# A change to a kernel

A Trainium2 kernel in raw Bass. Each change is traced through the code before it is run; then its result is given, and at the end why.

## The inputs

From the reference program:

~~~python
D_MODEL = 1024
BATCH = 1
SEQ = 256
DEPTH = 1
DEC_BATCH = 8
DEC_SEQ = 4
PAST_LEN = 1024
PAGE_SIZE = 128
ATTN_WIDTH = D_MODEL // 2
SSM_WIDTH = D_MODEL - ATTN_WIDTH
HEAD_DIM = 64
N_HEADS = ATTN_WIDTH // HEAD_DIM
DILATED_GROUPS = ((128, 1), (512, 4), (2048, 16))
MAX_WINDOW = max(w for w, _ in DILATED_GROUPS)
SSM_GROUP = 16
N_SSM_GROUPS = SSM_WIDTH // SSM_GROUP
SSM_STATE = 64
MIX_IN = 3 * ATTN_WIDTH + SSM_WIDTH
N_EXPERTS = 32
TOP_K = 4
D_FF = D_MODEL
SWIGLU_LIMIT = 7.0
SWIGLU_ALPHA = 1.702
MOE_BLOCK = 128
RMS_EPS = 1e-5
NEG_INF = -1e30
kernel_name = "hymba_dilated_s5_moe_step"
~~~

The reference program's inputs, by name, type and shape:

~~~text
x_prompt: float32 [1, 256, 1024]
x_sample: float32 [8, 4, 1024]
cache_k: float32 [1, 8, 1024, 8, 64]
cache_v: float32 [1, 8, 1024, 8, 64]
state_ssm_re: float32 [1, 8, 32, 64]
state_ssm_im: float32 [1, 8, 32, 64]
norm_mix_g: float32 [1, 1024]
w_in: float32 [1, 1024, 2048]
attn_out_norm_g: float32 [1, 512]
ssm_a_re: float32 [1, 32, 64]
ssm_a_im: float32 [1, 32, 64]
ssm_log_dt: float32 [1, 32]
ssm_b_re: float32 [1, 32, 64, 16]
ssm_b_im: float32 [1, 32, 64, 16]
ssm_c_re: float32 [1, 32, 16, 64]
ssm_c_im: float32 [1, 32, 16, 64]
ssm_d: float32 [1, 32, 16]
w_glu: float32 [1, 512, 512]
b_glu: float32 [1, 512]
ssm_out_norm_g: float32 [1, 512]
w_out: float32 [1, 1024, 1024]
norm_ffn_g: float32 [1, 1024]
w_router: float32 [1, 1024, 32]
b_router: float32 [1, 32]
w_moe1: float32 [1, 32, 1024, 2048]
b_moe1: float32 [1, 32, 2048]
w_moe2: float32 [1, 32, 1024, 1024]
b_moe2: float32 [1, 32, 1024]
norm_final_g: float32 [1024]
~~~

## The kernel

This version passes the check below. Parts that the changes do not touch are left out, as marked.

~~~python
from contextlib import ExitStack
import numpy as np
import concourse.bass as bass
from concourse import mybir
F32 = mybir.dt.float32
I32 = mybir.dt.int32
U32 = mybir.dt.uint32
ALU = mybir.AluOpType
ACT = mybir.ActivationFunctionType
AX = mybir.AxisListType.X
P = 128
D = 1024
J = D // P
SEQ, NB, NSEQ = 256, 8, 4
NS = NB * NSEQ
NTOK = SEQ + NS
TILES = [(0, P), (P, P), (SEQ, NS)]
# ... lines 18 to 21 left out
NEXP, TOPK, DFF = 32, 4, 1024
CAP = 32
NQ = D // (P // CAP)
CHUNKS = -(-NTOK // CAP)
# ... lines 26 to 37 left out
NPIECE = 12
NSLOT = 20
TURNS = 5
C_ID, C_GM, C_TRI, C_BP, C_BS, C_IOTA, C_QM = 0, 128, 256, 384, 768, 1600, 1984
C_STACK = 2048
C_TIE, C_PLACE, C_COL = 2080, 2112, 2144
# ... lines 44 to 64 left out
        at = C_BS + 512 + 160 * half
        c[:, at:at + P] = window_bias(qpos - (16 * (r % 32) + r // 32)[None, :])
        s = np.arange(NS)[None, :]
        same = (half * 4 + p // 8 % 4) == s // NSEQ
# ... lines 69 to 80 left out
def places():
    spread = sorted(range(NEXP - FIXED), key=lambda i: int(format(i + 1, "05b")[::-1], 2))
    rank = list(range(NEXP))
# ... lines 84 to 86 left out
def decoder_step(nc, I, O):
    with ExitStack() as ctx:
# ... lines 89 to 108 left out
        ident = con[:, C_ID:C_ID + P]
        tri = con[:, C_TRI:C_TRI + P]
        iota = con[:, C_IOTA:C_IOTA + 384]
        gmask = con[:, C_GM:C_GM + P]
        qmask = con[:, C_QM:C_QM + NB * 8].rearrange("p (b k) -> p b k", b=NB)
        stack = con[:, C_STACK:C_STACK + NEXP]
# ... lines 115 to 123 left out
        at = [3072]
# ... lines 125 to 127 left out
        sel = moe_buf(3 * CAP).rearrange("p (t s) -> p t s", t=3)
        selg = moe_buf(3 * P).rearrange("p (t q s) -> p t q s", t=3, s=CAP)
        pick = moe_buf(CAP)
        xs = moe_buf(NQ)
        xe = moe_buf(NQ).rearrange("p (m c) -> p m c", c=P)
# ... lines 133 to 138 left out
        posm = moe_buf(NEXP * 3).rearrange("p (e t) -> p e t", e=NEXP)
        gate = moe_buf(NEXP * 3).rearrange("p (e t) -> p e t", e=NEXP)
# ... lines 141 to 154 left out
        g_last = kvr_flat[:, 2048:2048 + D]
# ... lines 156 to 186 left out
        ssm_p = mixer[:, 4 * NTOK:4 * NTOK + 1024].rearrange("p (m i r t) -> p m i r t", m=2, i=2, r=2)
# ... lines 188 to 197 left out
        ones = sb("ones", [P, P])
# ... lines 199 to 201 left out
        sums = uni[:, 5760:6336].rearrange("p (a t) -> p a t", a=2)
        lgT = uni[:, 4608:4608 + NTOK]
        kvb = kvg.rearrange("p (b t) -> p b t", b=4)
        st = sb("st", [P, 96])
        gT = sb("gT", [3 * NEXP, P])
        rt_s = routing[:, 0:576].rearrange("p (t k e) -> p t k e", t=3, k=6)
        top = low_buf(3 * 32).rearrange("p (t k) -> p t k", t=3)
        tidx = sb("tidx", [P, 3, 8], U32)
        oh = routing[:, 576:960].rearrange("p (t k e) -> p t k e", t=3, k=TOPK)
        cnt = sb("cnt", [P, NEXP], I32)
        blk_n = sb("blk_n", [P, NEXP], I32)
        nblk = sb("nblk", [P, 2, NEXP])
        names_o = sb("names_o", [P, NEXP], I32)
        put = oh[0:NEXP, 0, :, :]
        rank = st[0:NEXP, 80:84]
        tie_row, place_row = con[0:NEXP, C_TIE:C_TIE + NEXP], con[0:NEXP, C_PLACE:C_PLACE + NEXP]
        tie_col, name_col = con[0:NEXP, C_COL:C_COL + 1], con[0:NEXP, C_COL + 1:C_COL + 2]
        ps = ctx.enter_context(nc.psum_tensor("ps", [P, 8, 512], F32))
        names = """x con prm win0 win1 wglu wout late gff kload0 kload1 vload0 vload1 vload2 vload3 out ss ms
# ... lines 221 to 223 left out
            wo_ps x2 ss3 ms3 rt3 hs3 h hT_ps lg rout gates posps cntr gT_ps gT chain_v chain_p
            gex ysv b2 etab_p etab_v gmx con_rest sc osel o_ev yfin
            sel selg pick gath xs xeT_ps xe hid glin sgm swc midr selT_ps selT mt_ps mt out_ps y comb
            w_used init blks dec""".split()
        S = {n: sem("s_" + n) for n in names}
        s_w = [sem(f"s_w{k}") for k in range(NSLOT)]
        NPRM = 11
        def bc(ap, shape):
            return ap.broadcast_to(shape)
# ... lines 233 to 236 left out
        def angles(pair, r):
            return bc(e_tab[:, r, 2 * pair:2 * pair + 2, :].unsqueeze(2), [P, 2, 2, HALF])
# ... lines 239 to 241 left out
        def slot(turn, k):
            return slots[(NPIECE * turn + k) % NSLOT]
        def landed(turn, k):
            return s_w[(NPIECE * turn + k) % NSLOT]
        def loads(turn, k):
            return 16 * ((NPIECE * turn + k) // NSLOT + 1)
        def piece(e, k):
            if k < 8:
                src = I["w_moe1"][0, bass.ds(e, 1), :, :].rearrange("a (q c m) (g n) -> (a c) q m g n", q=4, m=2, g=2)
                return src[:, k // 2, k % 2]
            src = I["w_moe2"][0, bass.ds(e, 1), :, :].rearrange("a (q c m) n -> (a c) q m n", q=4, m=2)
# ... lines 253 to 259 stand in the diff
                count = eng.value_load(cnt[0:1, bass.ds(e, 1)], min_val=1, max_val=NTOK)
                name = expert_at(eng, e) if named else None
                with eng.Fori(0, 2 * CAP, CAP) as p:
                    with eng.If(count > p):
                        with eng.Fori(p, 2 * p + CAP, CAP) as o:
                            with eng.If(count > 2 * o - p):
                                with eng.Fori(2 * o - p, 6 * o - 4 * p + CAP, CAP) as c:
                                    with eng.If(count > c):
                                        n = eng.snap(done, min_val=0, max_val=NEXP * CHUNKS)
                                        first = nc.s_assert_within(c, 0, CHUNKS * CAP - CAP, skip_runtime_bounds_check_because="p, o, c of the three loops give 0; 1, 2; 3 to 8 times CAP")
                                        block_of(n, turn, name, before, first)
                                        eng.reg_add(done, done, 1)
# ... lines 272 to 277 stand in the diff
        @block.sync
        def _(sp):
            sp.dma_start(x[:, 0:2, :], I["x_prompt"][0].rearrange("(t p) d -> p t d", p=P)).then_inc(S["x"], 16)
            sp.dma_start(x[0:NS, 2, :], I["x_sample"].rearrange("b t d -> (b t) d")).then_inc(S["x"], 16)
            sp.dma_start(con[:, 0:2 * P], I["con"][:, 0:2 * P]).then_inc(S["con"], 16)
            def small(dst, src):
                sp.dma_start(dst, src).then_inc(S["prm"], 16)
            def late(dst, src):
                sp.dma_start(dst, src).then_inc(S["late"], 16)
            wv = I["w_in"][0].rearrange("(p j) (g n) -> p g j n", j=J, g=4)
            with nc.allow_non_contiguous_dma(reason="parameters of a few hundred words"):
# ... lines 289 to 304 left out
                late(bro[:, :], I["b_router"].broadcast_to([P, NEXP]))
# ... lines 306 to 341 left out
            for a, nm in enumerate("kv"):
                sp.dma_start(O[nm + "_p"].rearrange("a b (t p) h e -> p (a b t) (h e)", p=P), kv_rows[:, a, 0:2, :]).then_inc(S["out"], 16)
                sp.dma_start(O[nm + "_s"].rearrange("a b t h e -> (a b t) (h e)"), kv_rows[0:NS, a, 2, :]).then_inc(S["out"], 16)
# ... lines 345 to 350 left out
            sp.dma_start(g_row, I["norm_ffn_g"].broadcast_to([P, D])).then_inc(S["gff"], 16)
            def fill(n):
                turn, k = divmod(n, NPIECE)
                sp.dma_start(slots[n], piece(turn, k)).then_inc(landed(turn, k), 16)
# ... lines 355 to 358 left out
            for t in range(3):
                sp.dma_start(b2_rows[NEXP * t:NEXP * t + NEXP, :], I["b_moe2"][0]).then_inc(S["b2"], 16)
            sp.wait_ge(S["osel"], 1)
            fill(9)
            fill(10)
            sp.wait_ge(S["glu_ps"], 4)
            fill(11)
            sp.wait_ge(S["wo_ps"], 3)
            for q in range(4):
                sp.dma_start(b1_rows[32 * q:32 * q + 32, :].rearrange("p (g n) -> p g n", g=2),
                             I["b_moe1"][0].rearrange("e (g q n) -> e q g n", g=2, q=4)[:, q]).then_inc(S["b2"], 16)
            for n in range(12, 18):
                fill(n)
            sp.wait_ge(S["lgT"], 1)
# ... lines 373 to 381 stand in the diff
                if k < NPIECE - 1:
                    sp.wait_ge(S["w_used"], ahead * (NPIECE - 1) + (k + 1))
                else:
                    sp.wait_ge(S["out_ps"], ahead + 1)
                later, k2 = divmod(k + NSLOT, NPIECE)
                sp.dma_start(slot(turn, k), piece(following[later - 1], k2)).then_inc(landed(turn, k), 16)
            whole, rest = divmod(NEXP * NPIECE - NSLOT, NPIECE)
            def blocks_ahead(e):
                return sp.value_load(blk_n[0:1, bass.ds(e, 1)], min_val=0, max_val=NEXP * CHUNKS)
            sp.wait_ge(S["blks"], 1)
            with sp.Fori(0, whole // TURNS) as g:
                for turn in range(TURNS):
                    e = g * TURNS + turn
                    ahead = blocks_ahead(e)
                    following = [expert_at(sp, e + 1), expert_at(sp, e + 2)]
                    for k in range(NPIECE):
                        refill(turn, following, k, ahead)
            for turn in range(whole % TURNS + 1):
                e = whole // TURNS * TURNS + turn
                ahead = blocks_ahead(e)
# ... lines 402 to 407 stand in the diff
            sp.wait_ge(S["yfin"], 3)
            for q in range(4):
                sp.dma_start(O["y_s"].rearrange("b t d -> (b t) d")[:, NQ * q:NQ * q + NQ], y_quarter[32 * q:32 * q + 32, :]).then_inc(S["out"], 16)
            sp.wait_ge(S["out"], 16 * 14)
        @block.gpsimd
        def _(pool):
            chain = [0]
            def link(ins):
                chain[0] += 1
                ins.then_inc(S["chain_p"], 1)
                pool.wait_ge(S["chain_p"], chain[0])
            tt = pool.tensor_tensor
            pool.memset(rt_s[:, :, :, :], 0.0)
            pool.memset(top[:, :, :], 0.0)
            pool.memset(tidx[:, :, :], 0).then_inc(S["zero"], 1)
            pool.wait_ge(S["exps"], 1)
            link(pool.tensor_copy(e_tab[:, 0, :, 0:1], prm[:, PA_C, :].unsqueeze(2)))
            link(pool.tensor_copy(e_tab[:, 1, :, 0:1], prm[:, PA_S, :].unsqueeze(2)))
            for level in range(4):
                m = 1 << level
                re, im = e_tab[:, 0, :, 0:m], e_tab[:, 1, :, 0:m]
                cr = bc(e_tab[:, 0, :, m - 1:m], [P, NI, m])
                ci = bc(e_tab[:, 1, :, m - 1:m], [P, NI, m])
# ... lines 431 to 441 left out
            ar, ai = (bc(prm[:, n, :].unsqueeze(2), [P, NI, NB]) for n in (PA_AR, PA_AI))
# ... lines 443 to 458 left out
            for pair in range(NPAIR):
                if pair == 3:
                    pool.wait_ge(S["proj_ev"], 8)
                    pool.wait_ge(S["con_rest"], 16)
                    for c in range(4):
                        q = qkvu[:, c, SEQ:].rearrange("p (b t) -> p b t", t=NSEQ).unsqueeze(2)
                        ins = tt(qz[:, c].rearrange("p b (k t) -> p b k t", t=NSEQ), bc(q, [P, NB, 8, NSEQ]),
                                 bc(qmask.unsqueeze(3), [P, NB, 8, NSEQ]), ALU.mult)
# ... lines 467 to 491 left out
            pool.memset(selg, 0.0).then_inc(S["selg"], 1)
            pool.memset(posm, -1.0)
            pool.memset(gate, 0.0).then_inc(S["swc"], 1)
            pool.memset(xs, 0.0).then_inc(S["zero"], 1)
        @block.scalar
        def _(act):
# ... lines 498 to 506 left out
            def features_out(j):
                act.wait_ge(S["xT_ps"], j + 1)
                A(accT[:, j, :], ps[:, 4 + j % 4, 0:NTOK], ACT.Copy, scale=gmx[:, j:j + 1]).then_inc(S["xT_a"], 1)
# ... lines 510 to 532 left out
            for n, c in enumerate([12, 13, 14, 15] + list(range(12))):
                if n == 3:
                    act.wait_ge(S["bT_ps"], 1)
                    A(bT[:, :, :], ps[:, 0:2, :], ACT.Copy).then_inc(S["bT"], 1)
                act.wait_ge(S["proj"], n + 1)
                A(qkvu[:, c, :], ps[:, 4 + n % 2, 0:NTOK], ACT.Copy).then_inc(S["proj_ev"], 1)
# ... lines 539 to 542 left out
                if n == 4:
                    act.wait_ge(S["bus_ps"], 1)
                    A(bus.rearrange("p (k n c) -> p n k c", k=4, n=4), ps[:, 0:4, 0:256].rearrange("p n (k c) -> p n k c", k=4), ACT.Copy).then_inc(S["bus"], 1)
            decays(7)
            act.wait_ge(S["proj_ev"], 16)
            A(kT1[:, :, P:P + NS], qkvu[:, 4:8, SEQ:], ACT.Copy).then_inc(S["kown"], 1)
            for n in range(6):
                a, t = divmod(n, 3)
                rows = TILES[t][1]
                act.wait_ge(S["kvr_ps"], n + 1)
                A(kv_rows[0:rows, a, t, :], ps[0:rows, 4 + n % 2, :], ACT.Copy).then_inc(S["kvr"], 1)
            def key_tile(n):
# ... lines 555 to 557 left out
                A(keys_to(n), ps[:, 4 + n % 2, :].rearrange("p (c n) -> p c n", c=4), ACT.Copy).then_inc(S["ktA"], 1)
# ... lines 559 to 570 left out
            def prompt_out(hh):
                act.wait_ge(S["pt_ps"], hh + 1)
                A(ptb[:, hh % 2, :], ps[:, 6 + hh % 2, 0:3 * P], ACT.Copy).then_inc(S["pt"], 1)
            def probs_out(half):
                act.wait_ge(S["pts_ps"], half + 1)
                A(p_T[:, 0:512], ps[:, 0, :], ACT.Copy)
                A(p_T[:, 512:640], ps[:, 1, 0:P], ACT.Copy)
                A(p_T[0:NS, 640:768], ps[0:NS, 1, P:2 * P], ACT.Copy).then_inc(S["pts"], 1)
            def rows_of(half):
                act.wait_ge(S["pv"], half + 1)
                A(o_s[half], ps[:, 2, :], ACT.Copy).then_inc(S["o_ev"], 1)
# ... lines 582 to 609 left out
            A(st_out[0:NI, 0:2, :], ps[0:NI, 1, 0:2 * P].rearrange("p (r n) -> p r n", r=2), ACT.Copy)
            A(st_out[:, 2:4, :], ps[:, 1, 2 * P:4 * P].rearrange("p (r n) -> p r n", r=2), ACT.Copy).then_inc(S["sto"], 1)
            for b in range(4):
                act.wait_ge(S["glu_ps"], b + 1)
                A(kvb[:, b, :], ps[:, 4 + b, 0:NTOK], ACT.Sigmoid, bias=bgl[:, b:b + 1]).then_inc(S["glu"], 1)
# ... lines 615 to 621 left out
            def early_out(jj):
                act.wait_ge(S["hT_ps"], jj + 1)
                A(accT[:, 2 * jj:2 * jj + 2, 0:P], pairs(jj)[:, :, 0:P], ACT.Copy)
                A(accT[:, 2 * jj:2 * jj + 2, SEQ:], pairs(jj)[:, :, P:P + NS], ACT.Copy).then_inc(S["xT_a"], 1)
# ... lines 626 to 634 left out
                A(st[:, 51 + t:52 + t], st[:, 51 + t:52 + t], ACT.Sqrt).then_inc(S["rt3"], 1)
            early_out(2)
            early_out(3)
            act.wait_ge(S["hT_ps"], 5)
            A(accT[:, 0:4, P:2 * P], ps[:, 4, :].rearrange("p (a n) -> p a n", a=4), ACT.Copy).then_inc(S["xT_a"], 1)
            act.wait_ge(S["hT_ps"], 6)
            act.wait_ge(S["hs3"], 1)
            for t, (_, n) in enumerate(TILES):
                ins = A(h[0:n, t, :], h[0:n, t, :], ACT.Copy, scale=st[0:n, 54 + t:55 + t])
            ins.then_inc(S["hs3"], 1)
# ... lines 645 to 652 stand in the diff
                act.wait_ge(S["selT_ps"], n + 1)
                A(selT, ps[:, 5, 0:3 * P], ACT.Copy).then_inc(S["selT"], 1)
                act.wait_ge(S["out_ps"], n + 1)
                A(y, ps[:, 7, 0:NQ], ACT.Copy).then_inc(S["y"], 1)
            act.wait_ge(S["cntr"], 1)
            total = run_experts(act, act_pass)
            A(st[:, 93:94], st[:, 94:95], ACT.Sqrt)
            act.wait_ge(S["comb"], 3 + 1)
            A(sig, ps[:, 4, 0:NQ], ACT.Square, accum_out=st[:, 62:63]).then_inc(S["ss"], 1)
            act.wait_ge(S["comb"], 3 + 3)
            for t in range(2):
                ins = A(h[:, t, :].rearrange("p (q n) -> p q n", q=4), ps[:, 0:4, NQ * t:NQ * t + NQ], ACT.Square, accum_out=st[:, 60 + t:61 + t])
# ... lines 665 to 668 left out
        def _(dve):
            chain = [0]
            def link(ins):
                chain[0] += 1
                ins.then_inc(S["chain_v"], 1)
                dve.wait_ge(S["chain_v"], chain[0])
            tt, ts, stt = dve.tensor_tensor, dve.tensor_scalar, dve.scalar_tensor_tensor
            dve.memset(ones[:, :], 1.0)
# ... lines 677 to 679 left out
            ts(st[:, 3:6], st[:, 0:3], 1.0 / D, EPS, ALU.mult, ALU.add).then_inc(S["ms"], 1)
            dve.wait_ge(S["rt"], 1)
            link(dve.reciprocal(st[:, 6:9], st[:, 3:6]))
            for t, (_, n) in enumerate(TILES):
                ins = ts(xn[0:n, t, :], x[0:n, t, :], st[0:n, 6 + t:7 + t], None, ALU.mult)
# ... lines 685 to 687 left out
            dtb = bc(ld[0:NI, 0:2].unsqueeze(2), [NI, 2, 64])
# ... lines 689 to 691 left out
            def features_out(j):
                dve.wait_ge(S["xT_ps"], j + 1)
                ts(accT[:, j, :], ps[:, 4 + j % 4, 0:NTOK], gmx[:, j:j + 1], None, ALU.mult).then_inc(S["xT_d"], 1)
# ... lines 695 to 699 left out
            link(ts(prm[:, 11, :], prm[:, PA_TH, :], TWO_PI / 4, None, ALU.add))
# ... lines 701 to 703 left out
            link(ts(kk, two, 1.0 / TWO_PI, ROUND, ALU.mult, ALU.add))
            link(ts(kk, kk, -ROUND, None, ALU.add))
            link(stt(two, kk, -TP_HI, two, ALU.mult, ALU.add))
            link(stt(two, kk, -TP_LO, two, ALU.mult, ALU.add))
            ts(two, two, PI_IN, -PI_IN, ALU.min, ALU.max).then_inc(S["red"], 1)
# ... lines 709 to 713 left out
            gm4 = bc(gmask.unsqueeze(1), [P, 4, P])
            tt(cT[:, 0, :].rearrange("p (b n) -> p b n", b=4), ps[:, 2, :].rearrange("p (b n) -> p b n", b=4), gm4, ALU.mult)
            stt(cT[:, 1, :].rearrange("p (b n) -> p b n", b=4), ps[:, 3, :].rearrange("p (b n) -> p b n", b=4), -1.0, gm4, ALU.mult, ALU.mult).then_inc(S["xn"], 1)
# ... lines 717 to 720 left out
            ts(q(15), q(PA_AR), -1.0, None, ALU.add)
# ... lines 722 to 741 left out
            for g in range(2):
                rows = slice(64 * g, 64 * g + 64)
# ... lines 744 to 771 left out
            for pair in range(NPAIR):
# ... lines 773 to 796 left out
                for k in range(2):
                    first = by_half[:, 1, k, :, 0]
# ... lines 799 to 801 left out
                if pair % 2 and pair >= 3:
                    blk = pair // 2 - 1
                    dve.wait_ge(S["yps"], 2 * (blk + 1))
                    stt(yS[:, blk, 0:SEQ], qkvu[:, 12 + blk, 0:SEQ], dsk[:, blk:blk + 1], ps[:, 2 + blk % 2, 0:SEQ], ALU.mult, ALU.add).then_inc(S["yS_ready"], 1)
            dve.wait_ge(S["yps"], NPAIR)
            stt(yS[:, 3, 0:SEQ], qkvu[:, 15, 0:SEQ], dsk[:, 3:4], ps[:, 3, 0:SEQ], ALU.mult, ALU.add).then_inc(S["yS_ready"], 1)
            def pair_out(hp):
                dve.wait_ge(S["o_ps"], 2 * hp + 2)
                dve.tensor_copy(aT[:, hp, 0:SEQ], ps[:, 3, 0:SEQ]).then_inc(S["aT"], 1)
            def prompt_maxima(hh):
# ... lines 812 to 816 left out
                ts(st[:, 12 + 2 * b:14 + 2 * b], st[:, 10:12], -1.0, None, ALU.mult).then_inc(S["nm"], 1)
            def prompt_normalise(hh):
# ... lines 819 to 822 left out
                ts(prb[:, b, P:], prb[:, b, P:], st[:, 21 + 2 * b:22 + 2 * b], None, ALU.mult).then_inc(S["pn"], 1)
            def sample_maxima(half):
# ... lines 825 to 831 left out
                ts(st[:, 73:74], st[:, 72:73], -1.0, None, ALU.mult).then_inc(S["nms"], 1)
            def sample_normalise(half):
                dve.wait_ge(S["exs"], half + 1)
                link(dve.reciprocal(st[:, 75:76], st[:, 74:75]))
                ts(p_s[half], p_s[half], st[:, 75:76], None, ALU.mult).then_inc(S["pns"], 1)
# ... lines 837 to 882 left out
            for half in range(2):
                for g in range(2):
                    rows = slice(64 * g, 64 * g + 64)
                    dst = aT[rows, :, SEQ + 16 * half:SEQ + 16 * half + 16].rearrange("p c (b t) -> p c b t", t=NSEQ)
                    dve.tensor_copy(dst, sel_o[rows, half, :, :, g, :]).then_inc(S["aTs"], 1)
            dve.wait_ge(S["sqA"], 1)
            dve.wait_ge(S["aTs"], 4)
            tt(aT[:, :, :], aT[:, :, :], bc(gat.unsqueeze(2), [P, 4, NTOK]), ALU.mult).then_inc(S["mixa"], 1)
            dve.tensor_reduce(sums[:, 0, :], sqa.rearrange("p b t -> p t b"), AX, ALU.add)
            for b in range(4):
                dve.wait_ge(S["glu"], b + 1)
                link(tt(sqs[:, b, :], yS[:, b, :], kvb[:, b, :], ALU.mult))
                stt(kvb[:, b, :], yS[:, b, :], gss[:, b:b + 1], kvb[:, b, :], ALU.mult, ALU.mult).then_inc(S["mix"], 1)
            link(tt(sqs, sqs, sqs, ALU.mult))
            dve.tensor_reduce(sums[:, 1, :], sqs.rearrange("p b t -> p t b"), AX, ALU.add).then_inc(S["sq"], 1)
            dve.wait_ge(S["ssq"], 1)
            for t, (_, n) in enumerate(TILES):
                ins = ts(st[0:n, 36 + 2 * t:38 + 2 * t], ps[0:n, 5, 2 * t:2 * t + 2], 1.0 / 512, EPS, ALU.mult, ALU.add)
# ... lines 901 to 903 left out
            for k, t in enumerate(SERVED):
                n = TILES[t][1]
                dve.wait_ge(S["wo_ps"], k + 1)
                if t == 2:
                    for a in range(2):
                        for c in range(2):
                            q = 64 * a + 32 * c
                            xv = x[0:n, t, 512 * c:512 * c + 512]
                            ins = stt(xv, ps[q:q + n, 4, :], st[0:n, 42 + 2 * t + a:43 + 2 * t + a], xv, ALU.mult, ALU.add)
# ... lines 913 to 915 left out
                else:
                    b0 = 4 * t
                    xv = x[0:n, t, :].rearrange("p (a n) -> p a n", a=2)
                    link(stt(xv, ps[0:n, b0:b0 + 2, :], st[0:n, 42 + 2 * t:43 + 2 * t], xv, ALU.mult, ALU.add))
                    stt(xv, ps[0:n, b0 + 2:b0 + 4, :], st[0:n, 43 + 2 * t:44 + 2 * t], xv, ALU.mult, ALU.add).then_inc(S["x2"], 1)
                if k == 0:
                    dve.wait_ge(S["gff"], 16)
# ... lines 923 to 926 left out
                ts(st[:, 51 + t:52 + t], st[:, 48 + t:49 + t], 1.0 / D, EPS, ALU.mult, ALU.add).then_inc(S["ms3"], 1)
                dve.wait_ge(S["rt3"], k + 1)
                ins = dve.reciprocal(st[:, 54 + t:55 + t], st[:, 51 + t:52 + t])
            ins.then_inc(S["hs3"], 1)
            dve.wait_ge(S["hs3"], 1)
# ... lines 932 to 934 left out
            dve.tensor_copy(lgT, ps[:, 5, 0:NTOK]).then_inc(S["lgs"], 1)
            dve.wait_ge(S["zero"], 3)
            dve.wait_ge(S["lg"], 1)
            lg, masks, es = rt_s[:, :, 0, :], rt_s[:, :, 1, :], rt_s[:, :, 2, :]
            for t, (_, n) in enumerate(TILES):
                ins = stt(lg[0:n, t, :], ps[0:n, 6, 32 * t:32 * t + 32], st[0:n, 54 + t:55 + t], bro[0:n, :], ALU.mult, ALU.add)
            link(ins)
            for t, (_, n) in enumerate(TILES):
                ins = dve.max(top[0:n, t, 0:8], lg[0:n, t, :])
            link(ins)
            for t, (_, n) in enumerate(TILES):
                ins = dve.max_index(tidx[0:n, t, :], top[0:n, t, 0:8], lg[0:n, t, :])
            link(ins)
            link(dve.tensor_copy(top[:, :, 16:20], tidx[:, :, 0:4]))
            tt(es, lg, bc(top[:, :, 0:1], [P, 3, NEXP]), ALU.subtract).then_inc(S["rout"], 1)
            o1 = oh
            link(tt(o1, bc(iota[:, 0:NEXP].unsqueeze(1).unsqueeze(1), [P, 3, TOPK, NEXP]), bc(top[:, :, 16:20].unsqueeze(3), [P, 3, TOPK, NEXP]), ALU.is_equal))
            dve.tensor_reduce(masks, o1.rearrange("p t k e -> p t e k"), AX, ALU.add).then_inc(S["mask"], 1)
            dve.wait_ge(S["mask"], 1)
            dve.wait_ge(S["gex"], 1)
# ... lines 955 to 988 stand in the diff
            ts(blk_n[:, :], nblk[:, 1, :], -1.0, None, ALU.add).then_inc(S["blks"], 1)
            def gating(n):
                dve.wait_ge(S["hid"], n)
                ts(glu_b, ps[:, 5, 0:NQ], LIMIT, None, ALU.min).then_inc(S["glin"], 1)
                ts(lin, ps[:, 5, NQ:2 * NQ], LIMIT, -LIMIT, ALU.min, ALU.max).then_inc(S["swc"], 1)
                dve.wait_ge(S["glin"], n)
                dve.wait_ge(S["swc"], n * 2)
                stt(lin, lin, 1.0, glu_b, ALU.add, ALU.mult).then_inc(S["swc"], 1)
                dve.wait_ge(S["swc"], n * 2 + 1)
                dve.wait_ge(S["sgm"], n)
# ... lines 999 to 1023 stand in the diff
            gating(total)
            dve.memset(st[:, 91:92], 0.0).then_inc(S["pick"], 1)
            dve.memset(st[:, 92:93], 0.0).then_inc(S["xs"], 1)
            dve.wait_ge(S["ss"], 3)
            ts(st[:, 63:65], st[:, 60:62], 1.0 / D, EPS, ALU.mult, ALU.add)
            dve.wait_ge(S["ssq"], 2)
            ts(st[:, 65:66], ps[:, 5, 0:1], 1.0 / D, EPS, ALU.mult, ALU.add).then_inc(S["ms"], 1)
            dve.wait_ge(S["rt"], 3)
            dve.wait_ge(S["gff"], 16 * 6)
            dve.reciprocal(st[:, 66:69], st[:, 63:66]).then_inc(S["ms"], 1)
            dve.wait_ge(S["ms"], 4)
            for t in range(2):
                by_quarter = lambda rows: rows.rearrange("p (q n) -> p q n", q=4)
                stt(by_quarter(x[:, t, :]), ps[:, 0:4, NQ * t:NQ * t + NQ], st[:, 66 + t:67 + t], by_quarter(g_last), ALU.mult, ALU.mult).then_inc(S["yfin"], 1)
            stt(y_quarter, ps[:, 4, 0:NQ], st[:, 68:69], g_quarter, ALU.mult, ALU.mult).then_inc(S["yfin"], 1)
        @block.tensor
        def _(pe):
            mm, tp = pe.matmul, pe.transpose
            pe.wait_ge(S["con"], 16)
            pe.wait_ge(S["xn"], 1)
            def features(j):
                if j >= 4:
                    pe.wait_ge(S["xT_a"] if j % 2 else S["xT_d"], j // 2 - 1)
                for t, (t0, n) in enumerate(TILES):
                    ins = tp(ps[:, 4 + j % 4, t0:t0 + n], xn[0:n, t, j::J], ident[0:n, 0:n])
# ... lines 1049 to 1053 left out
            for a, src in enumerate((par[0:NI, 0:P], par[0:NI, P:2 * P], st_out[0:NI, 0, :], st_out[0:NI, 1, :])):
                ins = tp(ps[:, 0, NI * a:NI * a + NI], src, ident[0:NI, 0:NI])
# ... lines 1056 to 1058 left out
            for r in range(2):
                for b in range(4):
                    tp(ps[:, 2 + r, P * b:P * b + P], cnat[:, r, b, :], ident)
                ins = tp(ps[:, 1, P * r:P * r + P], h0row[:, r, :], ident)
            ins.then_inc(S["prmT"], 1)
            blocks = [12, 13, 14, 15] + list(range(12))
            def project(n):
# ... lines 1066 to 1074 left out
                for j in range(J):
                    ins = mm(ps[:, 4 + n % 2, 0:NTOK], w_in[:, c // 4, j, P * (c % 4):P * (c % 4) + P], accT[:, j, :],
# ... lines 1077 to 1081 left out
            for r in range(2):
                for b in range(4):
                    ins = tp(ps[:, r, P * b:P * b + P], xb[:, r, P * b:P * b + P], ident)
# ... lines 1085 to 1088 left out
            def bu(pair):
                if pair >= 1:
                    pe.wait_ge(S["bu_used"], pair)
                for r in range(2):
                    for i in (2 * pair, 2 * pair + 1):
                        rows, blk = slice(32 * (i % 4), 32 * (i % 4) + 32), i // 4
                        ins = mm(ps[:, 6 + i % 2, SEQ * r:SEQ * r + SEQ], bT[rows, r, P * blk:P * blk + P], qkvu[rows, 12 + blk, 0:SEQ], start=True, stop=True)
                ins.then_inc(S["bu"], 1)
            def bu_samples():
                for i in range(NI):
                    rows, blk = slice(32 * (i % 4), 32 * (i % 4) + 32), i // 4
# ... lines 1100 to 1117 left out
            def kv_tokens(n):
                a, t = divmod(n, 3)
                t0, rows = TILES[t]
# ... lines 1121 to 1144 left out
            def scores(b):
# ... lines 1146 to 1154 left out
                for hp in range(4):
                    ins = mm(ps[32 * hp:32 * hp + 32, 1, 0:P + NS], qz[:, hp, b, :], kT1[:, hp, :], start=(b % 4 == 0), stop=(b % 4 == 3),
                             skip_group_check=True)
                ins.then_inc(S["sc"], 1)
            def probs(half):
# ... lines 1160 to 1163 left out
                mm(ps[0:NS, 1, P:2 * P], p_s[half][:, 640:672], by_batch, start=True, stop=True).then_inc(S["pts_ps"], 1)
# ... lines 1165 to 1206 left out
            def prompt_scores(hh):
                b, hp, rows = hh % 2, hh // 2, slice(64 * (hh % 2), 64 * (hh % 2) + 64)
# ... lines 1209 to 1211 left out
                mm(ps[:, 6 + b, P:3 * P], qkvu[rows, hp, P:SEQ], qkvu[rows, 4 + hp, 0:SEQ], start=True, stop=True).then_inc(S["s_ps"], 1)
            def prompt_transposes(hh):
# ... lines 1214 to 1217 left out
                tp(ps[:, 6 + b, 2 * P:3 * P], prb[:, b, 2 * P:3 * P], ident).then_inc(S["pt_ps"], 1)
            def prompt_values(hh):
                b, hp, rows = hh % 2, hh // 2, slice(64 * (hh % 2), 64 * (hh % 2) + 64)
# ... lines 1221 to 1226 left out
                mm(ps[rows, 3, P:SEQ], kv_rows[:, 1, 1, 64 * hh:64 * hh + 64], ptb[:, b, SEQ:], start=False, stop=True, skip_group_check=True).then_inc(S["o_ps"], 1)
# ... lines 1228 to 1282 left out
            for kb in range(4):
                pe.wait_ge(S["mix"], kb + 1)
                for a, src in enumerate((aT, kvb)):
                    for c in range(2):
                        q = 64 * a + 32 * c
                        ins = mm(ps[q:q + 32, 4, :], src[:, kb, SEQ:], w_out[:, 4 * a + kb, 512 * c:512 * c + 512],
                                 start=(kb == 0), stop=(kb == 3), skip_group_check=True)
            ins.then_inc(S["wo_ps"], 1)
            def mixed_rows(t, a):
                t0, src = TILES[t][0], (aT, kvb)[a]
                for kb in range(4):
                    for c in range(2):
                        ins = mm(ps[:, 4 * t + 2 * a + c, :], src[:, kb, t0:t0 + P], w_out[:, 4 * a + kb, 512 * c:512 * c + 512],
# ... lines 1296 to 1301 left out
            for t, (t0, n) in enumerate(TILES):
                for a in range(2):
                    ins = mm(ps[0:n, 5, 2 * t + a:2 * t + a + 1], sums[:, a, t0:t0 + n], ones[:, 0:1], start=True, stop=True)
# ... lines 1305 to 1314 left out
            for j in range(J):
                at = 256 * (j % 2)
                tp(ps[:, j // 2, at:at + P], h[:, 0, j::J], ident)
                ins = tp(ps[:, j // 2, at + P:at + P + NS], h[0:NS, 2, j::J], ident[0:NS, 0:NS])
# ... lines 1319 to 1321 left out
            for j in range(J):
                ins = tp(ps[:, 4 + j // 4, P * (j % 4):P * (j % 4) + P], h[:, 1, j::J], ident)
                if j % 4 == 3:
                    ins.then_inc(S["hT_ps"], 1)
            def residual(q):
                mm(ps[:, q, :].rearrange("p (t n) -> p t n", t=2), ident, x[:, 0:2, NQ * q:NQ * q + NQ], start=True, stop=True, skip_group_check=True)
# ... lines 1328 to 1331 left out
            for k in range(2):
                for q in range(4):
                    j = 4 * k + q
                    ins = mm(ps[32 * q:32 * q + 32, 5, 0:NTOK], wr[:, j, :], accT[:, j, :], start=(k == 0), stop=(k == 1), skip_group_check=True)
            ins.then_inc(S["lgT"], 1)
            residual(1)
            pe.wait_ge(S["lgs"], 1)
            for t, (t0, n) in enumerate(TILES):
                ins = mm(ps[0:n, 6, 32 * t:32 * t + 32], lgT[:, t0:t0 + n], stack, start=True, stop=True)
            ins.then_inc(S["lg"], 1)
            residual(2)
            residual(3)
            for q in range(4):
                mm(ps[32 * q:32 * q + 32, 4, 0:NQ], ident[0:NS, 0:NS], x[0:NS, 2, NQ * q:NQ * q + NQ], start=True, stop=True, skip_group_check=True)
            pe.wait_ge(S["mask"], 1)
            for t, (t0, n) in enumerate(TILES):
# ... lines 1348 to 1382 stand in the diff
                for q in range(4):
                    ins = mm(ps[:, q, NQ * t:NQ * t + NQ], selT[quarter(q), P * t:P * t + P], y[quarter(q), :], start=False, stop=True, skip_group_check=True)
# ... lines 1385 to 1396 stand in the diff
                pe.wait_ge(S["xs"], n + 1)
                for m in range(2):
                    ins = tp(ps[:, 6, NQ + P * m:NQ + P * m + P], xs[:, m::2], ident)
                ins.then_inc(S["xeT_ps"], 1)
            def first_bias():
                for q in range(4):
                    mm(hidden(q), pick[quarter(q), :], b1_rows[quarter(q), :].rearrange("p (g n) -> p g n", g=2), start=True, stop=False, skip_group_check=True)
            def pe_pass(n, turn, e, before, first):
                def first_product(k):
                    pe.wait_ge(landed(turn, k), before + loads(turn, k))
                    for q in range(4):
                        ins = mm(hidden(q), xe[:, k % 2, quarter(k // 2)], slot(turn, k)[:, :, NQ * q:NQ * q + NQ], start=False, stop=(k == 7),
                                 skip_group_check=True)
                    return ins
                def second_product(k):
                    pe.wait_ge(landed(turn, k), before + loads(turn, k))
                    for m in range(2):
                        for q in range(4):
                            ins = mm(ps[quarter(q), 7, 0:NQ], mt[:, m, quarter(k - 8)], slot(turn, k)[:, m, NQ * q:NQ * q + NQ],
                                     start=(k == 8 and m == 0), stop=(k == 11 and m == 1), skip_group_check=True)
                    return ins
                pe.wait_ge(S["xe"], n + 1)
# ... lines 1419 to 1427 left out
                gather(n + 1)
                pe.wait_ge(S["midr"], n + 1)
                for m in range(2):
                    ins = tp(ps[:, 7, P * m:P * m + P], mid[:, m::2], ident)
                ins.then_inc(S["mt_ps"], 1)
                sum_back(2)
                pe.wait_ge(S["selg"], n + 2)
                for t in range(3):
                    ins = tp(ps[:, 5, P * t:P * t + P], selg[:, t, :, :].rearrange("p q s -> p (q s)"), ident)
                ins.then_inc(S["selT_ps"], 1)
                pe.wait_ge(S["mt"], n + 1)
                for k in range(8, NPIECE):
                    ins = second_product(k)
                    if k == NPIECE - 1:
                        ins.then_inc(S["out_ps"], 1)
                    else:
# ... lines 1444 to 1454 stand in the diff
            sum_back(0).then_inc(S["comb"], 1)
            sum_back(1).then_inc(S["comb"], 1)
            pe.wait_ge(S["ss"], 2)
            for q in range(4):
                ins = mm(ps[quarter(q), 5, 0:1], stack, st[:, 62:63], start=True, stop=True)
            ins.then_inc(S["ssq"], 1)
_INS = """x_prompt x_sample cache_k cache_v state_ssm_re state_ssm_im norm_mix_g w_in attn_out_norm_g
    ssm_a_re ssm_a_im ssm_log_dt ssm_b_re ssm_b_im ssm_c_re ssm_c_im ssm_d w_glu b_glu ssm_out_norm_g
    w_out norm_ffn_g w_router b_router w_moe1 b_moe1 w_moe2 b_moe2 norm_final_g""".split()
_OUTS = [("y_p", (1, SEQ, D)), ("y_s", (NB, NSEQ, D)), ("k_p", (1, 1, SEQ, H, HD)), ("v_p", (1, 1, SEQ, H, HD)),
# ... lines 1465 to 1472 left out
    arrays, ins, outs = {}, {}, {}
# ... lines 1474 to 1476 left out
        ins[name] = nc.dram_tensor(f"in_{name}_dram", a.shape, _mybir.dt.from_np(a.dtype), kind="ExternalInput").ap()
# ... lines 1478 to 1482 left out
~~~

## The check

Each version is built for the chip and then run in the instruction-level simulator with its race detector on. The run must end, and the outputs must be finite and agree with the reference within bounds. A version can fail by a data race, a semaphore race, a deadlock, NaN or inf, wrong values, a read of memory that it has not written, or a refusal by the build. The simulator fills memory that was never written with NaN and refuses most reads of bytes that still belong to an earlier tile.

## Change 1, to the kernel above

~~~diff
--- before.py
+++ after.py
@@ -253,7 +253,7 @@
             return src[:, k - 8]
         def expert_at(eng, place):
             return eng.value_load(names_o[0:1, bass.ds(place, 1)], min_val=0, max_val=NEXP - 1)
-        def run_experts(eng, block_of, named=False):
+        def run_experts(eng, block_of, named=False, between=None):
             done = eng.alloc_register()
             eng.reg_mov(done, 0)
             def expert(turn, e, before):
@@ -272,6 +272,8 @@
             with nc.Fori(0, NEXP // TURNS, engines=[eng.engine], hint_back_edge=eng is nc.tensor) as g:
                 for turn in range(TURNS):
                     expert(turn, g * TURNS + turn, g * (16 * TURNS * NPIECE // NSLOT))
+            if between:
+                between()
             for turn in range(NEXP % TURNS):
                 expert(turn, NEXP // TURNS * TURNS + turn, 16 * (NEXP // TURNS * TURNS * NPIECE // NSLOT))
             return eng.snap(done, min_val=NEXP, max_val=NEXP * CHUNKS)
@@ -373,9 +375,7 @@
             fill(18)
             sp.wait_ge(S["cntr"], 1)
             fill(19)
-            sp.wait_ge(S["comb"], 3)
             g_final = I["norm_final_g"].rearrange("(a d) -> a d", a=1)
-            sp.dma_start(g_last, g_final.broadcast_to([P, D])).then_inc(S["gff"], 16)
             for q in range(4):
                 sp.dma_start(g_quarter[32 * q:32 * q + 32, :], g_final[:, NQ * q:NQ * q + NQ].broadcast_to([NS, NQ])).then_inc(S["gff"], 16)
             def refill(turn, following, k, ahead):
@@ -402,6 +402,8 @@
                 following = [expert_at(sp, e + d) for d in (1, 2) if e + d < NEXP]
                 for k in range(NPIECE if turn < whole % TURNS else rest):
                     refill(turn, following, k, ahead)
+            sp.wait_ge(S["comb"], 3)
+            sp.dma_start(g_last, g_final.broadcast_to([P, D])).then_inc(S["gff"], 16)
             for t in range(2):
                 sp.wait_ge(S["yfin"], t + 1)
                 sp.dma_start(O["y_p"][0, P * t:P * t + P, :], x[:, t, :]).then_inc(S["out"], 16)
@@ -645,8 +647,8 @@
             act.wait_ge(S["rout"], 1)
             A(rt_s[:, :, 2, :], rt_s[:, :, 2, :], ACT.Exp).then_inc(S["gex"], 1)
             act.wait_ge(S["gT_ps"], 1)
-            A(gT[0:2 * NEXP, :], ps[0:2 * NEXP, 6, 0:P], ACT.Copy)
-            A(gT[2 * NEXP:, 0:NS], ps[2 * NEXP:3 * NEXP, 6, 0:NS], ACT.Copy).then_inc(S["gT"], 1)
+            A(gT[0:2 * NEXP, :], ps[0:2 * NEXP, 7, SEQ:SEQ + P], ACT.Copy)
+            A(gT[2 * NEXP:, 0:NS], ps[2 * NEXP:3 * NEXP, 7, SEQ:SEQ + NS], ACT.Copy).then_inc(S["gT"], 1)
             def act_pass(n, turn, e, before, first):
                 act.wait_ge(S["glin"], n + 1)
                 A(sig, glu_b, ACT.Sigmoid, scale=ALPHA).then_inc(S["sgm"], 1)
@@ -955,34 +957,57 @@
             link(tt(es, es, masks, ALU.mult))
             link(dve.tensor_reduce(top[:, :, 24:25], es, AX, ALU.add))
             link(dve.reciprocal(top[:, :, 25:26], top[:, :, 24:25]))
-            tt(es, es, bc(top[:, :, 25:26], [P, 3, NEXP]), ALU.mult).then_inc(S["gates"], 1)
-            dve.wait_ge(S["gates"], 1)
+            dve.wait_ge(S["posps"], 1)
+            link(stt(rt_s[:, :, 3, :], ps[:, 7, 0:96].rearrange("p (t e) -> p t e", t=3), 1.0, masks, ALU.add, ALU.mult))
             def by_expert(table, u, n):
                 return table[0:n, :, u].rearrange("p e t -> p t e")
             for u, n in ((slice(0, 2), P), (slice(2, 3), NS)):
+                ins = ts(by_expert(posm, u, n), rt_s[0:n, u, 3, :], -1.0, None, ALU.add)
+            link(ins)
+            slot_of = lambda n: bc(iota[0:n, 0:CAP].unsqueeze(1), [n, 3, CAP])
+            dve.wait_ge(S["selg"], 1)
+            tt(sel, slot_of(P), bc(posm[:, 0, :].unsqueeze(2), [P, 3, CAP]), ALU.is_equal).then_inc(S["sel"], 1)
+            tt(es, es, bc(top[:, :, 25:26], [P, 3, NEXP]), ALU.mult).then_inc(S["gates"], 1)
+            dve.wait_ge(S["posps"], 2)
+            stt(put[:, 0, :], ps[0:NEXP, 5, NTOK:NTOK + 32], float(NEXP), tie_row, ALU.mult, ALU.add)
+            link(stt(rank[:, 0:1], ps[0:NEXP, 5, NTOK + 32:NTOK + 33], float(NEXP), tie_col, ALU.mult, ALU.add))
+            link(ts(put[:, 1, :], put[:, 0, :], rank[:, 0:1], None, ALU.is_gt))
+            link(dve.tensor_reduce(rank[:, 1:2], put[:, 1, :], AX, ALU.add))
+            link(ts(put[:, 1, :], place_row, rank[:, 1:2], None, ALU.is_equal))
+            ts(put[:, 2, :], put[:, 1, :], name_col, None, ALU.mult)
+            ts(put[:, 3, :], put[:, 1, :], ps[0:NEXP, 5, NTOK + 32:NTOK + 33], None, ALU.mult).then_inc(S["gates"], 1)
+            dve.wait_ge(S["gates"], 1)
+            for u, n in ((slice(0, 2), P), (slice(2, 3), NS)):
                 ins = dve.tensor_copy(by_expert(gate, u, n), es[0:n, u, :])
+            link(ins)
             def in_all_quadrants(table):
                 for q in range(1, 4):
                     ins = dve.tensor_copy(table[32 * q:32 * q + 32, :, 2], table[0:NS, :, 2])
                 return ins
+            dve.tensor_copy(pick, bc(stack[:, 0:1], [P, CAP])).then_inc(S["pick"], 1)
+            dve.wait_ge(S["gath"], 1)
+            dve.tensor_copy(xs, ps[:, 6, 0:NQ]).then_inc(S["xs"], 1)
+            dve.wait_ge(S["gT_ps"], 2)
+            dve.tensor_copy(names_o[:, :], ps[:, 5, 384:416])
+            ts(cnt[:, :], ps[:, 5, 416:448], 1.0, None, ALU.max)
+            link(ts(nblk[:, 0, :], ps[:, 5, 416:448], 1.0, (CAP - 1) / 2, ALU.max, ALU.add))
+            dve.tensor_copy(st[:, 80:81], st[:, 81:82]).then_inc(S["cntr"], 1)
+            dve.wait_ge(S["xeT_ps"], 1)
+            dve.tensor_copy(xe, ps[:, 6, NQ:2 * NQ].rearrange("p (m c) -> p m c", c=P)).then_inc(S["xe"], 1)
+            in_all_quadrants(gate)
+            link(in_all_quadrants(posm))
+            for q in range(1, 4):
+                rows = slice(CAP * q, CAP * q + CAP)
+                ins = tt(sel[rows, 2, :], iota[rows, 0:CAP], bc(posm[rows, 0, 2:3], [CAP, CAP]), ALU.is_equal)
             link(ins)
-            in_all_quadrants(gate)
-            dve.wait_ge(S["posps"], 1)
-            link(stt(rt_s[:, :, 3, :], ps[:, 7, 0:96].rearrange("p (t e) -> p t e", t=3), 1.0, masks, ALU.add, ALU.mult))
-            for u, n in ((slice(0, 2), P), (slice(2, 3), NS)):
-                ts(by_expert(posm, u, n), rt_s[0:n, u, 3, :], -1.0, None, ALU.add)
-            stt(put[:, 0, :], ps[0:NEXP, 7, 96:128], float(NEXP), tie_row, ALU.mult, ALU.add)
-            link(stt(rank[:, 0:1], ps[0:NEXP, 7, 128:129], float(NEXP), tie_col, ALU.mult, ALU.add))
-            link(ts(put[:, 1, :], put[:, 0, :], rank[:, 0:1], None, ALU.is_gt))
-            link(dve.tensor_reduce(rank[:, 1:2], put[:, 1, :], AX, ALU.add))
-            link(ts(put[:, 1, :], place_row, rank[:, 1:2], None, ALU.is_equal))
-            ts(put[:, 2, :], put[:, 1, :], name_col, None, ALU.mult)
-            ts(put[:, 3, :], put[:, 1, :], ps[0:NEXP, 7, 128:129], None, ALU.mult).then_inc(S["gates"], 1)
-            link(in_all_quadrants(posm))
-            dve.wait_ge(S["gT_ps"], 2)
-            dve.tensor_copy(names_o[:, :], ps[:, 7, 192:224])
-            ts(cnt[:, :], ps[:, 7, 224:256], 1.0, None, ALU.max).then_inc(S["cntr"], 1)
-            link(ts(nblk[:, 0, :], ps[:, 7, 224:256], 1.0, (CAP - 1) / 2, ALU.max, ALU.add))
+            def gated_selection(gb):
+                for q in range(P // CAP):
+                    rows = slice(CAP * q, CAP * q + CAP)
+                    tt(selg[:, 0:2, q, :], sel[:, 0:2, :], gb[:, 0:2, :], ALU.mult)
+                    ins = tt(selg[rows, 2, q, :], sel[rows, 2, :], gb[rows, 2, :], ALU.mult)
+                ins.then_inc(S["selg"], 1)
+            dve.wait_ge(S["sel"], 1)
+            gated_selection(bc(gate[:, 0, :].unsqueeze(2), [P, 3, CAP]))
             link(ts(nblk[:, 0, :], nblk[:, 0, :], 1.0 / CAP, ROUND, ALU.mult, ALU.add))
             link(ts(nblk[:, 0, :], nblk[:, 0, :], -ROUND, None, ALU.add))
             link(dve.tensor_tensor_scan(nblk[:, 1, :], ones[:, 0:NEXP], nblk[:, 0, :], 0.0, ALU.mult, ALU.add))
@@ -999,25 +1024,22 @@
                 tt(mid, lin, sig, ALU.mult).then_inc(S["midr"], 1)
                 dve.wait_ge(S["mt_ps"], n)
                 dve.tensor_copy(mt, ps[:, 7, 0:NQ].rearrange("p (m c) -> p m c", c=P)).then_inc(S["mt"], 1)
-            def dve_pass(n, turn, e, before, first):
+            def next_block(n, e, first):
                 ib = bc(iota[:, bass.ds(first, CAP)].unsqueeze(1), [P, 3, CAP])
                 pb = bc(posm[:, bass.ds(e, 1), :].rearrange("p e t -> p (e t)").unsqueeze(2), [P, 3, CAP])
                 dve.wait_ge(S["selg"], n + 1)
                 tt(sel, ib, pb, ALU.is_equal).then_inc(S["sel"], 1)
-                with dve.If(n > 0):
-                    gating(n)
+                gating(n)
                 dve.tensor_copy(pick, bc(stack[:, bass.ds(e, 1)], [P, CAP])).then_inc(S["pick"], 1)
                 dve.wait_ge(S["gath"], n + 1)
                 dve.tensor_copy(xs, ps[:, 6, 0:NQ]).then_inc(S["xs"], 1)
                 dve.wait_ge(S["xeT_ps"], n + 1)
                 dve.tensor_copy(xe, ps[:, 6, NQ:2 * NQ].rearrange("p (m c) -> p m c", c=P)).then_inc(S["xe"], 1)
                 dve.wait_ge(S["sel"], n + 1)
-                gb = bc(gate[:, bass.ds(e, 1), :].rearrange("p e t -> p (e t)").unsqueeze(2), [P, 3, CAP])
-                for q in range(P // CAP):
-                    rows = slice(CAP * q, CAP * q + CAP)
-                    tt(selg[:, 0:2, q, :], sel[:, 0:2, :], gb[:, 0:2, :], ALU.mult)
-                    ins = tt(selg[rows, 2, q, :], sel[rows, 2, :], gb[rows, 2, :], ALU.mult)
-                ins.then_inc(S["selg"], 1)
+                gated_selection(bc(gate[:, bass.ds(e, 1), :].rearrange("p e t -> p (e t)").unsqueeze(2), [P, 3, CAP]))
+            def dve_pass(n, turn, e, before, first):
+                with dve.If(n > 0):
+                    next_block(n, e, first)
             dve.wait_ge(S["cntr"], 1)
             total = run_experts(dve, dve_pass, named=True)
             dve.memset(st[:, 90:91], 0.0).then_inc(S["sel"], 1)
@@ -1348,35 +1370,43 @@
                 for u in range(t + 1):
                     m = TILES[u][1]
                     w = tri[0:m, 0:n] if u == t else ones[0:m, 0:n]
-                    mm(ps[0:n, 7, 32 * t:32 * t + 32], w, rt_s[0:m, u, 1, :], start=(u == 0), stop=(u == t))
+                    ins = mm(ps[0:n, 7, 32 * t:32 * t + 32], w, rt_s[0:m, u, 1, :], start=(u == 0), stop=(u == t))
+            ins.then_inc(S["posps"], 1)
             for u in range(3):
                 m = TILES[u][1]
-                ins = mm(ps[0:NEXP, 7, 96:128], ones[0:m, 0:NEXP], rt_s[0:m, u, 1, :], start=(u == 0), stop=(u == 2))
+                mm(ps[0:NEXP, 5, NTOK:NTOK + 32], ones[0:m, 0:NEXP], rt_s[0:m, u, 1, :], start=(u == 0), stop=(u == 2))
             for u in range(3):
                 m = TILES[u][1]
-                ins = mm(ps[0:NEXP, 7, 128:129], rt_s[0:m, u, 1, :], ones[0:m, 0:1], start=(u == 0), stop=(u == 2))
+                ins = mm(ps[0:NEXP, 5, NTOK + 32:NTOK + 33], rt_s[0:m, u, 1, :], ones[0:m, 0:1], start=(u == 0), stop=(u == 2))
             ins.then_inc(S["posps"], 1)
+            def quarter(q):
+                return slice(CAP * q, CAP * q + CAP)
+            def gather(n):
+                pe.wait_ge(S["sel"], n + 1)
+                for t in range(3):
+                    for q in range(4):
+                        ins = mm(ps[quarter(q), 6, 0:NQ], sel[:, t, :], h[:, t, NQ * q:NQ * q + NQ], start=(t == 0), stop=(t == 2), skip_group_check=True)
+                ins.then_inc(S["gath"], 1)
+            pe.wait_ge(S["hs3"], 2)
+            gather(0)
             pe.wait_ge(S["gates"], 1)
             for t, (t0, n) in enumerate(TILES):
-                ins = mm(ps[NEXP * t:NEXP * t + NEXP, 6, 0:n], rt_s[0:n, t, 2, :], ident[0:n, 0:n], start=True, stop=True)
+                ins = mm(ps[NEXP * t:NEXP * t + NEXP, 7, SEQ:SEQ + n], rt_s[0:n, t, 2, :], ident[0:n, 0:n], start=True, stop=True)
             ins.then_inc(S["gT_ps"], 1)
-            pe.wait_ge(S["gT"], 1)
-            pe.wait_ge(S["b2"], 16 * 7)
+            pe.wait_ge(S["gates"], 2)
+            mm(ps[:, 5, 384:448], ones[0:NEXP, :], put[:, 2:4, :], start=True, stop=True).then_inc(S["gT_ps"], 1)
             def second_bias(t):
                 e0, n = NEXP * t, TILES[t][1]
                 for q in range(4):
                     out = ps[:, q, NQ * t:NQ * t + NQ] if t < 2 else ps[32 * q:32 * q + 32, 4, 0:NQ]
                     ins = mm(out, gT[e0:e0 + NEXP, 0:n], b2_rows[e0:e0 + NEXP, NQ * q:NQ * q + NQ], start=False, stop=True, skip_group_check=True)
                 ins.then_inc(S["comb"], 1)
-            second_bias(0)
-            pe.wait_ge(S["gates"], 2)
-            mm(ps[:, 7, 192:256], ones[0:NEXP, :], put[:, 2:4, :], start=True, stop=True).then_inc(S["gT_ps"], 1)
-            second_bias(2)
-            pe.wait_ge(S["comb"], 2)
-            second_bias(1)
-            pe.wait_ge(S["cntr"], 1)
-            def quarter(q):
-                return slice(CAP * q, CAP * q + CAP)
+            def second_biases():
+                pe.wait_ge(S["gT"], 1)
+                second_bias(0)
+                second_bias(2)
+                pe.wait_ge(S["comb"], 2)
+                second_bias(1)
             def sum_back(t):
                 if t == 2:
                     return mm(ps[:, 4, 0:NQ], selT[:, 2 * P:], y, start=False, stop=True, skip_group_check=True)
@@ -1385,12 +1415,6 @@
                 return ins
             def hidden(q):
                 return ps[quarter(q), 5, :].rearrange("p (g n) -> p g n", g=2)
-            def gather(n):
-                pe.wait_ge(S["sel"], n + 1)
-                for t in range(3):
-                    for q in range(4):
-                        ins = mm(ps[quarter(q), 6, 0:NQ], sel[:, t, :], h[:, t, NQ * q:NQ * q + NQ], start=(t == 0), stop=(t == 2), skip_group_check=True)
-                ins.then_inc(S["gath"], 1)
             def gathered_columns(n):
                 pe.wait_ge(S["pick"], n + 1)
                 pe.wait_ge(S["selT"], n + 1)
@@ -1444,11 +1468,11 @@
                         ins.then_inc(S["w_used"], 1)
                 gathered_columns(n + 1)
                 first_bias()
-            pe.wait_ge(S["hs3"], 2)
-            gather(0)
             gathered_columns(0)
+            pe.wait_ge(S["cntr"], 1)
+            pe.wait_ge(S["b2"], 16 * 7)
             first_bias()
-            total = run_experts(pe, pe_pass)
+            total = run_experts(pe, pe_pass, between=second_biases)
             pe.wait_ge(S["y"], total + 1)
             pe.wait_ge(S["selT"], total + 1)
             sum_back(2).then_inc(S["comb"], 1)
~~~

### Trace

1. Hunks in order.
   - `run_experts` gains `between`, called after the `Fori` of NEXP // TURNS = 6 rounds (30 places) and before the 2 tail places.
   - SP: `wait_ge(S["comb"], 3)` and the `g_last` load move behind the refills. The `g_quarter` loads lose that wait.
   - ACT: `gT` is read from bank 7, columns 256:384, instead of bank 6.
   - DVE: routing is reordered. The prologue now does block 0's `sel`, `pick`, `xs`, `xe` and `selg`. The put/rank inputs move to bank 5 at 288:321, and names/counts to bank 5 at 384:448.
   - DVE: `dve_pass` does `next_block` only for n > 0.
   - PE: `posps` is raised twice, `gather(0)` is early, `gT_ps` goes to bank 7, and the biases go into `second_biases`.
   - PE: the `cntr` and `b2` waits move in front of `first_bias`.

2. PE and DVE startup, by hand.
   - PE raises posps to 1 after the bank 7 0:96 products, fills bank 5 288:321, raises posps to 2, and waits `hs3` 2 and `sel` 1.
   - DVE waits posps 1, writes rt_s index 3, then `posm` (linked), then `sel` (sel = 1), then `es` (gates = 1).
   - It then waits posps 2, which PE issued before its `sel` wait. Put/rank raises gates to 2.
   - PE does gather(0) (gath = 1), waits gates 1, raises gT_ps to 1, waits gates 2, and raises gT_ps to 2.
   - DVE waits gath 1, sets xs = 1, waits gT_ps 2, raises cntr, and waits xeT_ps 1.
   - PE's `gathered_columns(0)` needs pick 1, xs 1 and selT 1, and stands before its own cntr wait. No cycle appears among the printed waits. The initial `selT` increment is in omitted lines; the end wait `total + 1` needs the same extra one.

3. Bank 7: can ACT's `gT` read meet PE or DVE?
   - DVE's read of 0:96 is linked before `sel` and gates 1, so PE's `ps[..., 7, SEQ:SEQ + n]` comes after it.
   - ACT reads after gT_ps 1. PE's next printed bank 7 write is the `mid` transpose after `midr` 1.
   - `midr` needs `sgm`, raised by the ACT sigmoid issued after both `gT` copies. The Trainium skill's PSUM page calls ScalarE's queue strict FIFO. Lines 1419 to 1427 are unseen. Columns end at 384, inside the bank.

4. Bank 5.
   - The logits at 0:288 were copied to `lgT` before `lgs`, which PE awaited, so 288:321 is free of readers.
   - DVE's reads of 288:320 and 320:321 end by gates 2, and only then does PE write 384:448.
   - DVE reads 384:416 once and 416:448 twice, the last under `link`. Then a copy in `st` raises cntr.
   - `first_bias` clears and fills bank 5 only after PE's `wait_ge(S["cntr"], 1)`. That line separates the two engines.

5. Bank 6: logits are read by the linked `stt` well before `sel`. gather(0) writes 0:256 and DVE copies it after gath 1. PE transposes into 256:512 only after `xs` 1. DVE reads those after xeT_ps 1, and gather(1) in pass 0 stands behind `wait_ge(S["xe"], n + 1)`. The order is complete.

6. Is block 0's `sel` right before the quadrant copies?
   - `posm` was memset to -1, so rows 32:128 of t = 2 compare with iota 0..31 and give 0. Rows 0:32 hold the 32 sample tokens, so gather(0) selects the right tokens.
   - DVE later writes `sel[rows, 2, :]` for q = 1..3, after gath 1, so PE is no longer reading. `link(ins)` precedes `gated_selection`.
   - `gate` is linked after its copy, and its quadrant copies precede the linked `posm` ones. `iota[rows]` and `posm[rows]` start in the same quadrant.

7. Is expert 0 really first? DVE uses `named=True`, while the prologue uses `posm[:, 0, :]`, `stack[:, 0:1]` and `gate[:, 0, :]`. SP's `fill` loads `piece(turn, k)` with raw turns 0 and 1 before names are known, so place 0 already had to be expert 0. `first` is 0 and the count is at least 1.

8. Counts.
   - `selg`: pool memset 1, prologue 2. PE pass 0 waits n + 2 = 2.
   - DVE pass 1 waits selg 2, makes sel 2, runs gating(1), waits gath 2 and xeT_ps 2, and makes selg 3.
   - Pass n overwrites `selg` only after xeT_ps n + 1, issued after pass n - 1's `selg` transposes. At the end sel = total, plus one from the memset on column 90, equals gather(total)'s wait.
   - `gates` 1 on DVE is met by its own older increment. Nothing is counted twice.

9. Late biases.
   - Banks 0 to 4 were opened by the residual products with `start=True`. Both `sum_back` and `second_bias` use start=False, so addition order alone changes.
   - `comb` reaches 3 after place 29; ACT's waits of 4 and 6 still follow the last three sums. gT is its own tensor, and gT = 1 is awaited.
   - b2 16 * 7 matches 3 + 4 loads and is awaited before the experts.

10. SP deadlock?
    - whole, rest = divmod(364, 12) = 30, 4. The refills of place 30 wait for `w_used` from that place, which PE reaches after `between`. Then comb 3 is already met.
    - `between` needs only gT and PE's own comb. Loads for `gff` total 1 + 4 + 1 = 6, as DVE's 16 * 6 expects.

11. Do `b2_rows` survive to place 29?
    - `g_last` still waits comb 3, now placed late. `g_quarter` has no such wait, and neither its location nor that of `b2_rows` is printed.
    - The scratch written from pass 0 on was formerly written after the biases were issued. An alias there would be a race or give wrong values, but no printed line shows one.

12. The dummy copy reads `st[:, 81:82]` on 128 partitions, while `rank` fills rows 0:32. ACT already reads `st[:, 94:95]` whole, with no printed writer, and column 51 + t is computed over all rows for the 32-row tile. An initial fill of `st` in the omitted lines fits those reads, though it is unseen.

13. Early `sel`, `pick` and `xe` against older users: posps 1 orders `sel` behind all earlier PE work, and gex 1 orders it behind earlier ACT work. DMA readers of aliased storage cannot be excluded from print.

14. Weighing: no certain fault was found. The riskiest new access is bank 5's reuse, closed by `pe.wait_ge(S["cntr"], 1)` before `first_bias()`. What remains open is storage overlap with `b2_rows` or `g_quarter`. A pass is expected; a data race is the next most likely result.

Verdict before the run: it passes the check (chance of passing: 80 in 100).

### Result

The version failed with a data race.

~~~text
PsumBankConflict: PSUM bank conflict (core 0): PE WRITE(ps) and the earlier PE WRITE(ps) both use PSUM bank 0, partitions 0-31, and nothing orders them: the earlier instruction is PE instruction #5538 and engine PE is only synchronized with PE instructions through #5537. PSUM collision: two Tensor Engine matmuls from different row tiles (stationary operands at SBUF partitions 32 and 0, tiling mode 32x128) write the same PSUM bank quadrant (partitions 0-127 and 0-127) without ordering. The PE array runs different row tiles of one tiling mode concurrently; on trn2 this is NRT error 1004 (PSUM_COLLISION) at 4 or more fp32 columns per matmul and silently wrong sums at 1-2 columns.
Prior Instruction I-5849 :  PE Matmult wait:S[s_comb]>=2 out=[dt.float32@ps_set+256:[[4096, 128], [1, 256]]] in=[dt.float32@kv_rows_set+100352:[[3072, 32], [1, 256]], dt.float32@gT_set+4096:[[128, 32], [1, 128]]] start_tensor_calc=False stop_tensor_calc=True tile_size=(32, 128) tile_position=(32, 0) 
Current Instruction I-5933 :  PE Matmult wait:S[s_y]>=R[PE_tmp_5889] out=[dt.float32@ps_set:[[4096, 128], [1, 256]]] in=[dt.float32@uni_set+5376:[[9440, 32], [1, 256]], dt.float32@uni_set+5888:[[9440, 32], [1, 128]]] start_tensor_calc=False stop_tensor_calc=True tile_size=(32, 128) tile_position=(0, 0) 
~~~

## Trying a fix

The prior instruction is `second_bias(1)`, q = 0: `gT_set+4096` over rows of 128 words is partition 32, and `ps_set+256` is columns 256:512 of bank 0. The current one, waiting on `s_y`, is `sum_back(0)`, q = 0, row tile 0, columns 0:256. The tiles differ and the bank is shared. The `comb` 2 wait orders PE only through #5537. Calling `between()` after place 29 puts the biases behind `gathered_columns` and `first_bias`; the next pass's `xe` wait covers transposes issued before them. Formerly those transposes followed the biases, so `xe` ordered them. A repair must await `comb` 3, raised by q = 3 of `second_bias(1)`. Ending `second_biases` with it covers every bank and wherever the left-out lines place the sums.

~~~diff
--- before.py
+++ after.py
@@ -1408,4 +1408,5 @@
                 pe.wait_ge(S["comb"], 2)
                 second_bias(1)
+                pe.wait_ge(S["comb"], 3)
             def sum_back(t):
                 if t == 2:
~~~

The new wait covers all four matmuls of `second_bias(1)` before any later `sum_back`. Its three increments are already issued by PE, so it cannot deadlock, and no count changes. `comb` 3 also still guards the `g_last` load over `b2_rows`. Earlier sums are separated from the biases by the `mt` or `selT` round trips, and the run got past the biases. A hidden fault in the two tail places or the ending remains possible, but a pass is likely. Chance of passing: 88 in 100.

The patched version passed the check.

The pass confirms that awaiting `comb` 3 closes the reported conflict; the patched version was not run on a chip. The patch cures the fault and gives up only overlap between the third bias and PE's later work. "A repair must await `comb` 3" is too strong: a wait that a later PE matmul's or transpose's completion meets would do as well, if it stands before the next mid-pass `sum_back`. The forecast's "Earlier sums are separated" rests in part on left-out lines, since the mid-pass sums for t = 0 and 1 are not printed.

## Why change 1 failed

The Trainium skill's PSUM page gives the rule: different row tiles of one tiling mode may not write one bank and quadrant at the same time, and software must order them. Before the change, the first gather and its transposes stood behind the biases and supplied that order. A chip raises error 1004 at 256 columns if the two overlap. Whether they do is not run: full-height `first_product` matmuls may stand between.

The trace in hindsight. Step 9 failed. It said that both `sum_back` and `second_bias` "use start=False, so addition order alone changes". It took queue order between two PE writes to one bank as enough and never compared row tiles. The printed slices give them: `gT[e0:e0 + NEXP, 0:n]` starts at 0, 32 or 64, and `selT[quarter(q), ...]` at 0, 32, 64 or 96. The existing `pe.wait_ge(S["comb"], 2)` before `second_bias(1)` was itself a clue that the change of row tile from 0 to 32 needed a wait.

Step 14 inherited the gap: it left open only storage overlap and never named the row tiles of banks 0 to 3.

Step 10 treated `between` only as a deadlock question. It did not ask which round trip had ordered the biases before the sums, and whether one still stood behind their new place.

The storage overlap that steps 11 and 14 left open is reported in neither run, and the patched version keeps that order of loads.

To carry over. When a TensorE write to a PSUM bank and quadrant that other TensorE work also writes is moved, compare the start partitions of the stationary operands on both sides of its new place. Where the row tiles differ in one tiling mode, find an explicit drain between the two writes, or a wait between them that only the completion of the earlier matmul, or of a later PE matmul or transpose, can meet, or keep the two writes in different banks or quadrants.
